# A change to a kernel

A Trainium2 kernel in raw Bass. Each change is traced through the code before it is run; then its result is given, and at the end why.

## The inputs

From the reference program:

~~~python
D_MODEL = 1024
BATCH = 1
SEQ = 256
DEPTH = 2
CHUNK = 64
Q_BLOCK = 128
N_A_LAYERS = DEPTH // 2
N_B_LAYERS = DEPTH - N_A_LAYERS
SSM_GROUP = 16
SSM_GROUPS = D_MODEL // SSM_GROUP
SSM_STATE = 64
DT_MIN = 0.001
DT_MAX = 0.1
N_HEADS = 16
QK_NOPE_DIM = 64
QK_ROPE_DIM = 32
V_HEAD_DIM = 64
Q_LORA_RANK = 256
KV_LORA_RANK = 256
ROPE_THETA = 10000.0
ATTN_SCALE = 1.0 / math.sqrt(QK_NOPE_DIM + QK_ROPE_DIM)
D_FF = ((8 * D_MODEL + 3 * 256 - 1) // (3 * 256)) * 256
EPS = 1e-6
HEAD_DIM = 64
MEM_LEN = 256
MEM_HEADS = 4
MEM_W = MEM_HEADS * HEAD_DIM
MIX_W = D_MODEL
BR_W = MIX_W - MEM_W
A_HEADS = BR_W // HEAD_DIM
B_HEADS = BR_W // (2 * HEAD_DIM)
LORA_W = 64
LORA_A = 64
N_A = DEPTH // 2
N_B = DEPTH - N_A
A_SHIFT = 3 * BR_W + LORA_W + LORA_A
A_IN = A_SHIFT + BR_W + 2 * MEM_W
B_IN = 2 * BR_W + 2 * MEM_W
NORM_EPS = 1e-6
LNX_EPS = 64e-5
_drawn_inputs = setup_inputs
def setup_inputs(seed=0):
    out = dict(first_inputs(seed))
    for name, value in second_inputs(seed + 1).items():
        if name != "x":
            out[name + "_2"] = value
    return out
def setup_inputs(seed=0):
    import zlib
    import numpy as np
    out = dict(_drawn_inputs(seed))
    spreads = {}
    factors = {'norm1_g': 7.839,
     'norm2_g': 2.709,
     's5_lam_re': 200.0,
     's5_b_glu': 8.0,
     'kv_ada_b': 3.423,
     'kv_norm_g': 8.0,
     'kv_a_norm_g': 8.0,
     'k_nope_norm_g': 8.0,
     'k_rope_norm_g': 8.0,
     'mla_q_norm_g': 8.0,
     'mla_q_nope_norm_g': 8.0,
     'mla_q_rope_norm_g': 8.0,
     'mem_norm_2': 8.0,
     'a_lnx_b_2': 22.008,
     'b_lam_k1_2': 25.53,
     'post_norm_2': 2.799,
     'a_w2_2': 8.0,
     'a_a0_2': 8.0,
     'a_a2_2': 3.308,
     'a_k_k_2': 8.0,
     'a_k_a_2': 8.0,
     'a_r_k_2': 2.908,
     'a_lnx_w_2': 8.0,
     'kv_norm_2': 8.0,
     'b_lam_q2_2': 2.921,
     'b_lam_k2_2': 32.109,
     'b_subln_2': 22.161}
    for name, (base, spread) in spreads.items():
        noise = np.random.default_rng([zlib.crc32(name.encode()), seed]).standard_normal(out[name].shape)
        drawn = base * np.exp(spread * noise) if base else spread * noise
        out[name] = __import__('jax').numpy.asarray(drawn.astype(out[name].dtype))
    for name, factor in factors.items():
        out[name] = (out[name] * factor).astype(out[name].dtype)
    return out
~~~

## The kernel

This version passes the check below. Parts that the changes do not touch are left out, as marked.

~~~python
from contextlib import ExitStack
import math
import numpy as np
import concourse.bass as bass
from concourse import mybir
F32 = mybir.dt.float32
I32 = mybir.dt.int32
ALU = mybir.AluOpType
ACT = mybir.ActivationFunctionType
AX_X = mybir.AxisListType.X
P = 128
T = 256
D = 1024
KC = D // P
FF = 2816
# ... lines 16 to 21 left out
BJ = 8
# ... lines 23 to 30 left out
MW = 256
# ... lines 32 to 36 left out
HB = 6
# ... lines 38 to 44 left out
RING = 4
PANEL = 2048
ARING = 2
EARLY = 20
WIDE = 20
HALF = 1024
ARENA = 30168
# ... lines 52 to 73 left out
    half = (p[:, None] // 64) == (p[None, :] // 64)
# ... lines 75 to 102 left out
        hi, lo = t[None, :], row[:, None]
# ... lines 104 to 108 left out
    bias = np.zeros((P, HB, 2, T), np.float32)
# ... lines 110 to 114 left out
    at, cols = {}, 0
    for n, a in parts.items():
        at[n] = (cols, a.shape[1])
        cols += a.shape[1]
    return at, np.concatenate([np.asarray(a, np.float32) for a in parts.values()], axis=1)
CONST_AT, CONSTANTS = shape_constants()
# ... lines 121 to 134 left out
    at, counts = {}, []
# ... lines 136 to 142 left out
def blocks_kernel(nc, a, constants, out):
    ctx = ExitStack()
    with ctx:
# ... lines 146 to 152 left out
        gains = sb("gains", 8 * KC)
# ... lines 154 to 157 left out
        ring = sb("ring", RING * PANEL)
        aring = sb("aring", ARING * PANEL)
        acc = sb("acc", PANEL)
# ... lines 161 to 165 left out
        def done(name):
            if name not in sems:
                sems[name] = ctx.enter_context(nc.semaphore(name))
            return sems[name]
        filled = [done(f"bank{b}_filled") for b in range(8)]
        emptied = [done(f"bank{b}_emptied") for b in range(8)]
        panel_landed = [done(f"panel{i}_landed") for i in range(2 * RING)]
# ... lines 173 to 183 left out
            def step(self):
                self.n += 1
                self.last = (done(self.name), self.n)
                return done(self.name), 1
            def signals(self, name):
                made[name] = made.get(name, 0) + 1
                self.last = (done(name), made[name])
                return done(name), 1
            def empties(self, key):
                b, n = use[key]
                self.last = (emptied[b], n)
                return emptied[b], 1
        def next_bank(key, pool="a"):
            b = POOLS[pool][turns[pool] % len(POOLS[pool])]
            turns[pool] += 1
            n = bank_uses[b]
            bank_uses[b] += 1
            use[key] = (b, n + 1)
            return emptied[b], n
        def fills(key):
            return filled[use[key][0]], 1
        def filled_at(key):
            b, n = use[key]
            return filled[b], n
        def emptied_at(key):
            b, n = use[key]
            return emptied[b], n
        def bank_of(key):
            return psum[:, use[key][0], :]
        def chunk_bank(key):
            return bank_of(key)[:, 0:NBR * CR].rearrange("p (i t) -> p i t", t=CR)
        def carve(base, n):
            return arena[:, base:base + n]
# ... lines 217 to 219 left out
        ident, ones, half = con("ident"), con("ones"), con("half")
        VEC_AT, VEC_N = vector_rows()
# ... lines 222 to 225 left out
        def cols(name, j, k):
            i, r, _ = VEC_AT[name]
            return vec[:, i * P + r + j:i * P + r + j + k]
        def ada_cols(layer, which):
            if layer == "kv":
                return ada[:, 96 + which * 8:96 + which * 8 + 8]
            return ada[:, layer * 48 + which * 8:layer * 48 + which * 8 + 8]
        ADA_BLOCKS = [(0, 0, PANEL), (0, PANEL, PANEL), (0, 2 * PANEL, HALF), (0, 2 * PANEL + HALF, HALF),
                      (1, 0, PANEL), ("kv", 0, PANEL), (1, PANEL, PANEL), (1, 2 * PANEL, PANEL)]
        ADA_PANELS = [(blk, ks) for blk, (_, _, n) in enumerate(ADA_BLOCKS)
# ... lines 236 to 238 left out
        xT3 = xT[:, :].rearrange("p (k t) -> p k t", t=T)
        hT3 = hT[:, :].rearrange("p (k t) -> p k t", t=T)
# ... lines 241 to 299 left out
        def ada_slot(i):
            if i < WIDE:
                return ADA_SLOTS[i], ADA_SLOTS[:i + 1].count(ADA_SLOTS[i])
            slot = i % ARING
            earlier = ADA_SLOTS.count(slot)
            return slot, earlier + (i - WIDE) // ARING + 1
        def ada_here(i):
            slot, turn_ = ada_slot(i)
# ... lines 308 to 318 left out
        def ada_taken(i):
            blk, ks = ADA_PANELS[i]
# ... lines 321 to 325 left out
        class Carver:
            def __init__(self, base=0):
                self.o = base
            def __call__(self, n):
                self.o += n
                assert self.o <= ARENA, self.o
                return carve(self.o - n, n)
        NGU = FF // P
        NDN = NGU // 2
        hid = carve(ARENA - FF // P * T, FF // P * T).rearrange("p (n t) -> p n t", t=T)
        m1 = Carver(2 * (2 * T + 2 * MW))
        h2 = m1(KC * T).rearrange("p (k t) -> p k t", t=T)
        raw_h = carve(m1.o - KC * T, KC * (T + 1)).rearrange("p (k t) -> p k t", t=T + 1)
        raw_a = aring[:, 0:KC * T].rearrange("p (k t) -> p k t", t=T)
        pair_sum = stat[:, :].rearrange("p (m t) -> p m t", t=T)[:, 0:4:3, :]
        square_sum = stat[:, 0:T]
        root_cols, rstd_cols = stat[:, T:T + 2], stat[:, T + 4:T + 6]
# ... lines 343 to 348 stand in the diff
        k_tok1, q_tok1 = [m1(2 * H1 * DQK).rearrange("p (b h n) -> p b h n", b=2, n=DQK) for _ in range(2)]
        v1 = m1(2 * D).rearrange("p (b n) -> p b n", n=D)
        HEADS_AT = m1.o
        qh = m1(H1 * T).rearrange("p (h t) -> p h t", t=T)
        kh = m1(H1 * T).rearrange("p (h t) -> p h t", t=T)
# ... lines 354 to 359 stand in the diff
        pos_f = m1(2)
        turned = m1(2 * H1 * DR).rearrange("p (m h n) -> p m h n", m=2, n=DR)
# ... lines 362 to 437 left out
        PLAN, at = [], 0
# ... lines 439 to 463 left out
        HEAD_LAG = 2
# ... lines 465 to 467 left out
        weights = []
        def in_columns(name, w, n_cols, order=None):
            rows_ = w.rearrange("(k p) n -> p k n", p=P)
# ... lines 471 to 477 stand in the diff
                if j < NDN:
                    for w in (wg, wu):
# ... lines 480 to 486 left out
        for ks in (slice(0, KVA_SPLIT), slice(KVA_SPLIT, KC)):
# ... lines 488 to 509 left out
        places += [carve(HEADS_AT + i * PANEL, PANEL) for i in range(RING)]
        order = list(range(2 * RING))
# ... lines 512 to 518 stand in the diff
            place.append(p)
            turn.append(len(uses[p]) + 1)
            before.append(uses[p][-1] if uses[p] else None)
            uses[p].append(i)
# ... lines 523 to 528 stand in the diff
        for blk, ks in ADA_PANELS:
            layer, at, n = ADA_BLOCKS[blk]
            ada_source.append(ada_w[layer][:, ks[0]:ks[-1] + 1, at:at + n])
        block = ctx.enter_context(nc.Block())
        @block.tensor
        def _(eng):
            pe = Program("tensor")
            def mm(dst, w, x, first=True, last=True):
                return eng.matmul(dst, w, x, start=first, stop=last)
            def panel():
                i = taken[0]
                taken[0] += 1
                return slot(i), (panel_landed[place[i]], 16 * turn[i])
# ... lines 542 to 798 left out
            def mean_of_sum(key, pool="a"):
                eng.wait_ge(*next_bank(key, pool))
                eng.wait_ge(done("square_sums"), SUMS.index(key) + 1)
                mm(bank_of(key)[:, 0:T], ones, square_sum).then_inc(*fills(key))
            def mean_columns(key, direct=(), pool="a"):
                eng.wait_ge(*next_bank(key, pool))
                ps = bank_of(key)
                for x, (sig, n, src) in enumerate((*direct, ("square_sums", SUMS.index(key) + 1, square_sum))):
                    eng.wait_ge(done(sig), n)
                    for b in range(2):
                        last = eng.matmul(ps[:, b:b + 1], src[:, b * P:(b + 1) * P], ones[:, 0:1],
                                          start=x == 0 and b == 0, stop=x == len(direct), skip_group_check=True)
                last.then_inc(*fills(key))
            def spread_rstd(key):
                eng.wait_ge(done("rstd_columns"), COLUMN_NORMS.index(key) + 1)
                ps = bank_of(key)
                for b in range(2):
                    last = mm(ps[:, T + b * P:T + (b + 1) * P], rstd_cols[:, b:b + 1].to_broadcast([P, P]), ident)
                last.then_inc(*pe.signals("rstd_spread"))
            def project(name, x, n_cols, chunks=KC, ready=None, pool="a", order=None):
                order = order or range((n_cols + 255) // 256)
                for i in order:
                    m = min(256, n_cols - 256 * i)
                    w, landed = panel()
                    eng.wait_ge(*landed)
# ... lines 824 to 826 left out
                    for j in range(m // P):
                        for k in range(chunks):
                            if ready and i == order[0] and j == 0:
# ... lines 830 to 835 stand in the diff
                def down(j):
                    w, landed = panel()
                    eng.wait_ge(*landed)
                    for kk in range(2):
# ... lines 840 to 843 left out
                        for c in range(KC):
# ... lines 845 to 847 left out
                            if j == NDN - 1 and kk == 1 and c % 2:
                                last.then_inc(*fills(("dn", l, c // 2)))
                    if j < NDN - 1:
                        last.then_inc(*pe.signals("down_used"))
                for j in range(NDN):
                    g, landed = panel()
                    eng.wait_ge(*landed)
# ... lines 855 to 885 stand in the diff
                    if j:
                        down(j - 1)
                down(NDN - 1)
            def attend(at, steps):
# ... lines 890 to 903 left out
                def values(p):
# ... lines 905 to 908 left out
                    for kb in range(2):
                        for r in range(2):
                            last = eng.matmul(ps[r * HD:(r + 1) * HD, 0:P], at.value(p, r, kb),
                                              at.turned[:, p % 2, r, kb * P:(kb + 1) * P], start=kb == 0, stop=kb == 1,
                                              skip_group_check=True)
# ... lines 914 to 936 left out
            def memory_kv(l):
                project(("k_mem", l), memn[l], MW, ready=("memn_ready", KC * l), pool="b")
                w, landed = panel()
# ... lines 940 to 1007 left out
            vw, landed = panel()
            eng.wait_ge(*landed)
            def v_mem_part(i):
                b, ks = i // 4, range(2 * (i % 4), 2 * (i % 4) + 2)
# ... lines 1012 to 1035 left out
            for t in range(H1 + HEAD_LAG + 1):
# ... lines 1037 to 1049 left out
                if t > HEAD_LAG + 1 and t % 2 == 0:
                    pair = (t - HEAD_LAG - 2) // 2
                    for h in (2 * pair, 2 * pair + 1):
                        eng.wait_ge(*emptied_at(("pt1", h)))
                    eng.wait_ge(*next_bank(("o1", pair), "b"))
                    ps = bank_of(("o1", pair))
                    for b, lo, keys in ((0, 0, slice(0, T)), (1, P, slice(T, 3 * P))):
                        for r in range(2):
                            h = 2 * pair + r
                            last = eng.matmul(ps[r * DV:(r + 1) * DV, lo:T], v1[:, b, h * DV:(h + 1) * DV],
                                              head_t[:, h % 4, keys], start=b == 0, stop=b == 1, skip_group_check=True)
# ... lines 1061 to 1067 stand in the diff
            ps = bank_of(("a_in", A_ORDER[0])).rearrange("p (m t) -> p m t", t=T)
            for j in range(2):
                for k in range(KC):
                    if j == 0:
                        eng.wait_ge(done(f"raw_ready{k % 2}"), KC + k // 2 + 1)
# ... lines 1073 to 1126 left out
            BESIDE = {1: ("k_tok", k7, con7("eye64")), 2: ("v_tok", v7, con7("centre"))}
# ... lines 1128 to 1428 left out
            for i in range(4):
                w, landed = panel()
# ... lines 1431 to 1448 left out
        def _(sp):
# ... lines 1450 to 1479 left out
            for m, x in enumerate(groups):
                sp.dma_start(group_rows[:, m, :], x.rearrange("(g q) -> g q", q=P5)).then_inc(done("groups_landed"), 16)
            load_vectors((1, 2))
# ... lines 1483 to 1489 stand in the diff
                if place[i] >= RING:
                    key = weights[i][2]
                    sp.wait_ge(*filled_at(("gt", 3) if key[1] == 0 else ("s1", H1 - 1)))
                sp.dma_start(slot(i), weights[i][0]).then_inc(panel_landed[place[i]], 16)
            for i in range(2):
                sp.wait_ge(*emptied_at(("kernT", i)))
# ... lines 1496 to 1513 left out
        def _(eng):
            v = Program("vector")
            V = nc.vector
            def tt(dst, x, y, op):
                return V.tensor_tensor(dst, x, y, op)
            def ts(dst, x, s1, s2, op0, op1=ALU.bypass):
                return V.tensor_scalar(dst, x, s1, s2, op0, op1)
            def stt(dst, x, s, y, op0, op1):
                return V.scalar_tensor_tensor(dst, x, s, y, op0, op1)
            ada_next = [EARLY]
            def ada_panel():
                i = ada_next[0]
                ada_next[0] += 1
                blk, ks = ADA_PANELS[i]
                n = ADA_BLOCKS[blk][2]
                slot, turn_ = ada_slot(i)
# ... lines 1530 to 1560 left out
            def sum_squares(sig, base, pairs, src=sq3, last=3):
                for pair in pairs:
                    eng.wait_ge(done(sig), base + pair + 1)
                    if pair == 1:
                        tt(pair_sum, src[:, 0:2, :], src[:, 2:4, :], ALU.add).then_inc(*v.step())
                    else:
                        eng.wait_ge(*v.last)
                        tt(pair_sum, pair_sum, src[:, 2 * pair:2 * pair + 2, :], ALU.add).then_inc(*v.step())
                if pairs[-1] == last:
                    eng.wait_ge(*v.last)
                    tt(square_sum, pair_sum[:, 0, :], pair_sum[:, 1, :], ALU.add).then_inc(*v.signals("square_sums"))
# ... lines 1572 to 1768 left out
            V.tensor_copy(raw_h[:, :, T], ada_cols(0, 3)).then_inc(*v.signals("raw_shift"))
# ... lines 1770 to 1789 left out
                return bank_of(key)[:, T:2 * T]
            def scale_chunks(dst, gain, sig, chunks=KC, src=xT3, by=rstd):
# ... lines 1792 to 1814 stand in the diff
                    eng.wait_ge(*filled_at(("dn", l, c // 2)))
# ... lines 1816 to 1825 stand in the diff
                        eng.wait_ge(*emptied_at(("s", at.name, p, r)))
                    V.reciprocal(soft2[:, 2, 2 * p:2 * p + 2], soft2[:, 1, 2 * p:2 * p + 2]).then_inc(*v.step())
# ... lines 1828 to 1848 left out
            V.tensor_copy(rstd, inverse_columns(("ms", 1))).then_inc(*v.empties(("ms", 1)))
# ... lines 1850 to 1865 left out
            V.tensor_copy(pos_f, pos_i.bitcast(I32)).then_inc(*v.empties(("ms", 2)))
# ... lines 1867 to 1970 left out
            for t in range(H1 + HEAD_LAG + 1):
# ... lines 1972 to 1985 left out
                if t > HEAD_LAG and (t - HEAD_LAG - 1) % 2:
                    pair = (t - HEAD_LAG - 1) // 2
# ... lines 1988 to 1990 left out
            V.tensor_copy(raw_h[:, :, T], ada_cols(1, 3)).then_inc(*v.signals("raw_shift"))
            for c in range(KC):
# ... lines 1993 to 1996 left out
                if c % 2:
                    eng.wait_ge(*v.last)
                    ts(raw_h[:, c, 0:T], xT3[:, c, :], g[:, c:c + 1], None, ALU.mult).then_inc(*v.signals("raw_ready1"))
                if c in (5, 7):
                    sum_squares("squares", 8, (c // 2 - 1,))
# ... lines 2002 to 2009 stand in the diff
            ts(keep_k, cols("a_k_a_2", 0, 6), -1.0, 1.0, ALU.mult, ALU.add).then_inc(*v.step())
            inverse_root(("ms", 4))
# ... lines 2012 to 2278 left out
        def _(eng):
            s = Program("scalar")
            def act(dst, x, f, **k):
                return eng.activation(dst, x, f, **k)
# ... lines 2283 to 2411 left out
            for i in range(4):
# ... lines 2413 to 2418 left out
                for k in (2 * i, 2 * i + 1):
                    eng.wait_ge(done("x_ready"), k + 1)
                    act(raw_h[:, k, 0:T], xT3[:, k, :], ACT.Identity, scale=gains[:, k:k + 1])\
# ... lines 2422 to 2434 stand in the diff
                    if r == 3:
                        act(raw_a[:, 2 * pair, :], xT3[:, 2 * pair, :], ACT.Identity,
                            scale=cols("pre_norm_2", 0, KC)[:, 2 * pair:2 * pair + 1]).then_inc(*s.signals("raw_ready0"))
                    act(sq[:, pair * 2 * T:(pair + 1) * 2 * T], xT[:, pair * 2 * T:(pair + 1) * 2 * T], ACT.Square)\
                        .then_inc(*s.signals("squares"))
# ... lines 2440 to 2447 left out
            def shift(dst, layer, which, base):
                for k in range(KC):
# ... lines 2450 to 2455 stand in the diff
                    .then_inc(*s.signals("silu_ready"))
                extra(0)
                for c in range(1, NGU):
                    eng.wait_ge(*filled_at(("gu", l, c)))
                    ps = bank_of(("gu", l, c))
                    act(hid[:, c, :], ps[:, 0:T], ACT.Silu).then_inc(*s.signals("silu_ready"))
                    extra(c)
# ... lines 2463 to 2500 left out
            for pair in range(4):
                two = slice(2 * pair, 2 * pair + 2)
# ... lines 2503 to 2575 left out
            for t in range(H1 + HEAD_LAG):
                if t < H1:
                    if t >= 4:
                        eng.wait_ge(*filled_at(("pt1", t - 4)))
                    for u, lo, hi in ((2 * t, 0, P), (2 * t + 1, P, 3 * P)):
                        eng.wait_ge(done("max_mla"), 2 * t + 2)
                        act(head_p[:, t % 4, lo:hi], bank_of(("s1", t))[:, lo:hi], ACT.Exp, bias=soft[:, 0, u:u + 1],
                            accum_out=soft[:, 1, u:u + 1]).then_inc(*(s.empties(("s1", t)) if lo else s.step()))
                if t >= HEAD_LAG:
                    h = t - HEAD_LAG
                    eng.wait_ge(*filled_at(("pt1", h)))
                    if h >= 4:
                        eng.wait_ge(*filled_at(("o1", h // 2 - 2)))
                    act(head_t[:, h % 4, :], bank_of(("pt1", h))[:, 0:3 * P], ACT.Copy).then_inc(*s.empties(("pt1", h)))
# ... lines 2590 to 2597 stand in the diff
                for i in panels:
                    key, pos = ("a_in", i), A_ORDER.index(i)
                    eng.wait_ge(*(filled_at(key) if pos else emptied_at(key)))
# ... lines 2601 to 2856 left out
~~~

## The check

Each version is built for the chip and then run in the instruction-level simulator with its race detector on. The run must end, and the outputs must be finite and agree with the reference within bounds. A version can fail by a data race, a semaphore race, a deadlock, NaN or inf, wrong values, a read of memory that it has not written, or a refusal by the build. The simulator fills memory that was never written with NaN and refuses most reads of bytes that still belong to an earlier tile.

## Change 1, to the kernel above

~~~diff
--- before.py
+++ after.py
@@ -343,6 +343,11 @@
         SUMS = [("ms", 1), ("ms", 2), "ms_mem", ("ms", 3), ("ms", 4), ("ms_out", 0), ("ms", 5)]
         COLUMN_NORMS = [("ms", 1), ("ms", 2), ("ms_out", 0)]
         a9 = stat[:, 0:2 * T].rearrange("p (m t) -> p m t", t=T)
+        halves = Carver(m1.o + KC)
+        sums = halves(4 * 3 * HALF // 2)
+        h_sums = halves(KC * T).rearrange("p (x k t) -> p x k t", x=4, t=P)
+        first_sum, third_sum = [[halves(T).rearrange("p (m t) -> p m t", t=P) for _ in range(2)] for _ in range(2)]
+        up_rows = [halves(2 * T).rearrange("p (m t) -> p m t", t=T) for _ in range(2)]
         latent = [m1(2 * T).rearrange("p (k t) -> p k t", t=T) for _ in range(2)]
         latent_tok = [m1(2 * RKV).rearrange("p (b n) -> p b n", n=RKV) for _ in range(2)]
         krope_tok = m1(2 * DR).rearrange("p (b n) -> p b n", n=DR)
@@ -354,6 +359,8 @@
         k_sq = kh[:, :, :].rearrange("p h t -> p (h t)")[:, 0:2 * H1 * DN].rearrange("p (b h n) -> p b h n", b=2, n=DN)
         q_sq = qh[:, :, :].rearrange("p h t -> p (h t)")[:, 0:2 * H1 * DQK].rearrange("p (b h n) -> p b h n", b=2, n=DQK)
         o1 = m1(KC * T).rearrange("p (k t) -> p k t", t=T)
+        hid_sums = [acc[:, 0:12 * P], carve(m1.o - KC * T, 12 * P), aring[:, KC * T:KC * T + 9 * P]]
+        hid_sums = [x.rearrange("p (x j t) -> p x j t", x=3, t=P) for x in hid_sums]
         gain_rows = m1(2 * DQK).rearrange("p (m n) -> p m n", n=DQK)
         angle = m1(4 * DR).rearrange("p (m b n) -> p m b n", b=2, n=DR // 2)
         pos_i = m1(2)
@@ -471,7 +478,28 @@
             for i in order or range((n_cols + 255) // 256):
                 m = min(256, n_cols - 256 * i)
                 weights.append((rows_[:, :, 256 * i:256 * i + m], (rows_.shape[1], m), (*name, i)))
+        HALVED = (1,)
+        DOWN_PANELS = 3
+        UNITS = NDN - 1 + DOWN_PANELS * KC // 2
+        gate_up_at, down_at = {}, {}
+        def down_pairs(q):
+            return range(4 * q, min(4 * q + 4, NDN))
+        def swiglu_halves(l):
+            wg, wu = [a[x][l].rearrange("(k p) n -> p k n", p=P) for x in ("ffn_w_gate", "ffn_w_up")]
+            wd = a["ffn_w_down"][l].rearrange("(k p) n -> p k n", p=P)
+            for j in range(NDN):
+                gate_up_at[l, j] = len(weights)
+                for w in (wg, wu):
+                    weights.append((w[:, :, j * 256:(j + 1) * 256], (KC, 256), ("p7", l, j) if j else ("gu", l, 1)))
+            for i in range(KC // 2):
+                for q in range(DOWN_PANELS):
+                    ks = [2 * x for x in down_pairs(q)]
+                    down_at[l, DOWN_PANELS * i + q] = len(weights)
+                    weights.append((wd[:, ks[0]:ks[-1] + 2, i * 256:(i + 1) * 256], (2 * len(ks), 256),
+                                    ("half", l, DOWN_PANELS * i + q)))
         def swiglu_weights(l):
+            if l in HALVED:
+                return swiglu_halves(l)
             wg, wu = [a[x][l].rearrange("(k p) n -> p k n", p=P) for x in ("ffn_w_gate", "ffn_w_up")]
             wd = a["ffn_w_down"][l].rearrange("(j k p) n -> j p k n", k=2, p=P)
             for j in range(NDN + 1):
@@ -512,7 +540,7 @@
         uses = [[] for _ in places]
         place, turn, before = [], [], []
         for i, (_, _, key) in enumerate(weights):
-            wide = key[0] in ("gu", "down", "dn")
+            wide = key[0] in ("gu", "down", "dn", "p7", "half")
             p = next(p for p in order if wide or p < RING)
             order.remove(p)
             order.append(p)
@@ -523,6 +551,30 @@
         def slot(i):
             shape = weights[i][1]
             return places[place[i]][:, 0:shape[0] * shape[1]].rearrange("p (k n) -> p k n", n=shape[1])
+        def landed_at(i):
+            return panel_landed[place[i]], 16 * turn[i]
+        def silu_base(l):
+            return sum(NDN + 1 if x in HALVED else NGU for x in range(l))
+        def copy_of(l, j):
+            return (NDN - 1 + KC // 2) * HALVED.index(l) + j
+        def nth_of(l, j):
+            return (NDN - 1) * HALVED.index(l) + j - 1
+        def unit_of(l, j):
+            return UNITS * HALVED.index(l) + j - 1
+        def down_unit(l, d):
+            return UNITS * HALVED.index(l) + NDN - 1 + d
+        def panels_used(l, d):
+            n, (i, q) = DOWN_PANELS - 1, divmod(d, DOWN_PANELS)
+            return n * (KC // 2 * HALVED.index(l) + i) + q + 1
+        def unit_sums(j):
+            return sums[:, (j - 1) % 2 * 3 * HALF:((j - 1) % 2 + 1) * 3 * HALF].rearrange("p (x k n) -> p x k n", x=3, n=256)
+        def down_sums(d):
+            n = 3 * HALF // 2
+            return sums[:, d % 4 * n:(d % 4 + 1) * n].rearrange("p (x k n) -> p x k n", x=3, n=P)
+        def hid_pair(js):
+            return hid[:, 2 * js[0]:2 * js[-1] + 2, :].rearrange("p (j r) t -> p j r t", r=2)
+        def hid_sum(x, js):
+            return hid_sums[js[0] // 4][:, x, js[0] % 4:js[-1] % 4 + 1, :]
         ada_w = {l: a["ada_w"][l].rearrange("(k p) n -> p k n", p=P) for l in range(2)}
         ada_w["kv"] = a["kv_ada_w"].rearrange("(k p) n -> p k n", p=P)
         ada_source = []
@@ -830,6 +882,107 @@
                                 eng.wait_ge(done(ready[0]), ready[1] + k + 1)
                             last = mm(ps[:, j, :], w[:, k, j * P:(j + 1) * P], x[:, k, :], k == 0, k == chunks - 1)
                     last.then_inc(*fills(key))
+            def first_chunks(l, h_base, g, u):
+                eng.wait_ge(done("raw_shift"), l + 1)
+                for key, w in ((("gate0", l), g), (("gu", l, 0), u)):
+                    eng.wait_ge(*next_bank(key))
+                    ps = bank_of(key)
+                    for k in range(KC):
+                        if w is g:
+                            eng.wait_ge(done(f"raw_ready{k % 2}"), KC // 2 * l + k // 2 + 1)
+                        last = mm(ps[:, 0:T + 1], w[:, k, 0:P], raw_h[:, k, :], k == 0, k == KC - 1)
+                        if w is u and l == 0 and k == 1:
+                            mean_columns(("ms", 1))
+                        if w is u and l == 0 and k == 3:
+                            spread_rstd(("ms", 1))
+                    last.then_inc(*fills(key))
+                    if w is g and l:
+                        mean_of_sum(("ms", 3))
+                eng.wait_ge(*next_bank(("gu", l, 1)))
+                ps = bank_of(("gu", l, 1)).rearrange("p (m t) -> p m t", t=T)
+                for i, w in enumerate((g, u)):
+                    for k in range(KC):
+                        if i == 0:
+                            eng.wait_ge(done("h_ready"), h_base + k + 1)
+                        last = mm(ps[:, i, :], w[:, k, P:2 * P], hT3[:, k, :], k == 0, k == KC - 1)
+                last.then_inc(*fills(("gu", l, 1)))
+            def swiglu_of_halves(l, h_base):
+                g, landed = panel()
+                eng.wait_ge(*landed)
+                u, landed = panel()
+                eng.wait_ge(*landed)
+                first_chunks(l, h_base, g, u)
+                def multiply(key, w, x, first=True):
+                    ps = bank_of(key)
+                    for m in range(2):
+                        for k in range(KC // 2):
+                            last = eng.matmul(ps[:, m * P:(m + 1) * P], w[:, k, m * P:(m + 1) * P], x[:, k, :],
+                                              start=first and m == 0 and k == 0, stop=k == KC // 2 - 1,
+                                              skip_group_check=True)
+                    return last
+                lo, hi = slice(0, KC // 2), slice(KC // 2, KC)
+                t1, t2, t3, t4 = [h_sums[:, x] for x in range(4)]
+                for j in range(1, NDN):
+                    g, landed = panel()
+                    eng.wait_ge(*landed)
+                    u, landed = panel()
+                    eng.wait_ge(*landed)
+                    n, nth, pool = unit_of(l, j), nth_of(l, j), "ab"[j % 2]
+                    s1, s2, s4 = [unit_sums(j)[:, x] for x in range(3)]
+                    p1, p6, p7, p5 = [(x, l, j) for x in ("p1", "p6", "p7", "p5")]
+                    eng.wait_ge(*next_bank(p1, pool))
+                    multiply(p1, g[:, lo], hT3[:, lo, 0:P]).then_inc(*pe.signals("half_products"))
+                    eng.wait_ge(done("weights_combined"), 4 * n + 2)
+                    if j == 1:
+                        eng.wait_ge(done("tokens_combined"), 28 * HALVED.index(l) + 3)
+                    eng.wait_ge(*next_bank(p6, pool))
+                    multiply(p6, s2, t2).then_inc(*fills(p6))
+                    eng.wait_ge(done("weights_combined"), 4 * n + 3)
+                    eng.wait_ge(*next_bank(p7, pool))
+                    multiply(p7, u[:, lo], t3).then_inc(*pe.signals("half_products"))
+                    eng.wait_ge(*next_bank(p5, pool))
+                    multiply(p5, s1, t1).then_inc(*pe.signals("half_products"))
+                    eng.wait_ge(done("first_copied"), copy_of(l, j))
+                    multiply(p1, g[:, hi], hT3[:, hi, 0:P], False).then_inc(*fills(p1))
+                    eng.wait_ge(done("weights_combined"), 4 * n + 4)
+                    eng.wait_ge(done("halves_read"), 2 * nth + 2)
+                    multiply(p5, s4, hT3[:, hi, P:T], False).then_inc(*fills(p5))
+                    if j == 1:
+                        eng.wait_ge(done("tokens_combined"), 28 * HALVED.index(l) + 4)
+                    eng.wait_ge(done("halves_read"), 2 * nth + 1)
+                    multiply(p7, u[:, hi], t4, False).then_inc(*fills(p7))
+                for i in range(KC // 2):
+                    dp, dn = ("dp", l, i), ("dn", l, i)
+                    eng.wait_ge(*next_bank(dp))
+                    eng.wait_ge(*next_bank(dn, "b"))
+                    px, py = [bank_of(x).rearrange("p (x t) -> p x t", t=P) for x in (dp, dn)]
+                    for q in range(DOWN_PANELS):
+                        js = down_pairs(q)
+                        d = DOWN_PANELS * i + q
+                        w, landed = panel()
+                        eng.wait_ge(*landed)
+                        w = w.rearrange("p (j r) n -> p j r n", r=2)
+                        hp = hid_pair(js)
+                        s1, s2, s4 = [down_sums(d)[:, x] for x in range(3)]
+                        t1, t2, t4 = [hid_sum(x, js) for x in range(3)]
+                        def multiply(to, at, w, x):
+                            for jj in range(len(js)):
+                                last = eng.matmul(to[:, at, :], w[:, jj], x[:, jj], start=q == 0 and jj == 0 and at == 0,
+                                                  stop=q == DOWN_PANELS - 1 and jj == len(js) - 1, skip_group_check=True)
+                            return last
+                        if i == 0:
+                            eng.wait_ge(done("tokens_combined"), 28 * HALVED.index(l) + 4 + 8 * (q + 1))
+                        multiply(px, 0, w[:, :, 0, 0:P], hp[:, :, 0, 0:P])
+                        eng.wait_ge(done("weights_combined"), 4 * down_unit(l, d) + 4)
+                        multiply(px, 1, s2, t2)
+                        multiply(px, 2, w[:, :, 0, P:2 * P], hp[:, :, 0, P:T])
+                        last = multiply(px, 3, s1, t1)
+                        if q == DOWN_PANELS - 1:
+                            last.then_inc(*fills(dp))
+                        multiply(py, 0, w[:, :, 1, 0:P], hp[:, :, 1, 0:P])
+                        multiply(py, 1, s4, hp[:, :, 1, P:T])
+                        last = multiply(py, 2, w[:, :, 1, P:2 * P], t4)
+                        last.then_inc(*(fills(dn) if q == DOWN_PANELS - 1 else pe.signals("down_panel")))
             def swiglu(l, h_base, extra):
                 dn_free = [next_bank(("dn", l, i), "b") for i in range(4)]
                 dn = [bank_of(("dn", l, i)).rearrange("p (m t) -> p m t", t=T) for i in range(4)]
@@ -855,31 +1008,13 @@
                     u, landed = panel()
                     eng.wait_ge(*landed)
                     if j == 0:
-                        eng.wait_ge(done("raw_shift"), l + 1)
-                        for key, w in ((("gate0", l), g), (("gu", l, 0), u)):
-                            eng.wait_ge(*next_bank(key))
-                            ps = bank_of(key)
-                            for k in range(KC):
-                                if w is g:
-                                    eng.wait_ge(done(f"raw_ready{k % 2}"), KC // 2 * l + k // 2 + 1)
-                                last = mm(ps[:, 0:T + 1], w[:, k, 0:P], raw_h[:, k, :], k == 0, k == KC - 1)
-                                if w is u and l == 0 and k == 1:
-                                    mean_columns(("ms", 1))
-                                if w is u and l == 0 and k == 3:
-                                    spread_rstd(("ms", 1))
-                            last.then_inc(*fills(key))
-                            if w is g and l:
-                                mean_of_sum(("ms", 3))
-                    for m in range(2):
+                        first_chunks(l, h_base, g, u)
+                    for m in range(2) if j else ():
                         c = 2 * j + m
-                        if c == 0:
-                            continue
                         eng.wait_ge(*next_bank(("gu", l, c)))
                         ps = bank_of(("gu", l, c)).rearrange("p (m t) -> p m t", t=T)
                         for i, w in enumerate((g, u)):
                             for k in range(KC):
-                                if c == 1 and i == 0:
-                                    eng.wait_ge(done("h_ready"), h_base + k + 1)
                                 last = mm(ps[:, i, :], w[:, k, m * P:(m + 1) * P], hT3[:, k, :], k == 0, k == KC - 1)
                         last.then_inc(*fills(("gu", l, c)))
                     extra(j)
@@ -1061,7 +1196,7 @@
                     last.then_inc(*fills(("o1", pair)))
             eng.wait_ge(*emptied_at(("o1", H1 // 2 - 1)))
             project("wo1", o1, D)
-            swiglu(1, 3 * KC, lambda j: None)
+            swiglu_of_halves(1, 3 * KC)
             w, landed = panel()
             eng.wait_ge(*landed)
             eng.wait_ge(*next_bank(("a_in", A_ORDER[0])))
@@ -1483,7 +1618,11 @@
             def load(i):
                 if before[i] is not None:
                     key = weights[before[i]][2]
-                    if key[0] == "down":
+                    if key[0] == "half":
+                        i, q = divmod(key[2], DOWN_PANELS)
+                        last = q == DOWN_PANELS - 1
+                        sp.wait_ge(*(filled_at(("dn", key[1], i)) if last else (done("down_panel"), panels_used(*key[1:]))))
+                    elif key[0] == "down":
                         sp.wait_ge(done("down_used"), (NDN - 1) * key[1] + key[2] + 1)
                     else:
                         sp.wait_ge(*filled_at(key))
@@ -1792,23 +1931,174 @@
                 for k in range(chunks):
                     stt(dst[:, k, :], src[:, k, :], gain[:, k:k + 1], by, ALU.mult, ALU.mult)\
                         .then_inc(*v.signals(sig))
-            def swiglu(l, extra):
+            def combine_tokens(l, h_base):
+                eng.wait_ge(done("h_ready"), h_base + KC)
+                b11, b12, b21, b22 = [hT3[:, k:k + KC // 2, t:t + P] for k in (0, KC // 2) for t in (0, P)]
+                t1, t2, t3, t4 = [h_sums[:, x] for x in range(4)]
+                tt(t1, b12, b11, ALU.subtract).then_inc(*v.signals("tokens_combined"))
+                one = v.last
+                tt(t3, b22, b12, ALU.subtract).then_inc(*v.signals("tokens_combined"))
+                eng.wait_ge(*one)
+                tt(t2, b22, t1, ALU.subtract).then_inc(*v.signals("tokens_combined"))
+                eng.wait_ge(*v.last)
+                tt(t4, b21, t2, ALU.subtract).then_inc(*v.signals("tokens_combined"))
+            def combine_weights(l, j, part):
+                lo, hi = slice(0, KC // 2), slice(KC // 2, KC)
+                at, n = gate_up_at[l, j], unit_of(l, j)
+                g, u = slot(at), slot(at + 1)
+                s1, s2, s4 = [unit_sums(j)[:, x] for x in range(3)]
+                if part == 1:
+                    eng.wait_ge(*landed_at(at + 1))
+                    tt(s1, u[:, lo], u[:, hi], ALU.add).then_inc(*v.signals("weights_combined"))
+                elif part == 2:
+                    eng.wait_ge(*landed_at(at))
+                    eng.wait_ge(done("weights_combined"), 4 * n + 1)
+                    tt(s2, s1, g[:, lo], ALU.subtract).then_inc(*v.signals("weights_combined"))
+                elif part == 3:
+                    tt(u[:, lo], g[:, lo], u[:, lo], ALU.subtract).then_inc(*v.signals("weights_combined"))
+                else:
+                    eng.wait_ge(done("weights_combined"), 4 * n + 2)
+                    tt(s4, g[:, hi], s2, ALU.subtract).then_inc(*v.signals("weights_combined"))
+            def combine_down(l, d):
+                n = len(down_pairs(d % DOWN_PANELS))
+                w = slot(down_at[l, d]).rearrange("p (j r) n -> p j r n", r=2)
+                a11, a12, a21, a22 = [w[:, :, r, m:m + P] for m in (0, P) for r in range(2)]
+                s1, s2, s4 = [down_sums(d)[:, x, 0:n] for x in range(3)]
+                eng.wait_ge(*landed_at(down_at[l, d]))
+                if d >= 4:
+                    i, q = divmod(d - 4, DOWN_PANELS)
+                    if q < DOWN_PANELS - 1:
+                        eng.wait_ge(done("down_panel"), panels_used(l, d - 4))
+                    else:
+                        eng.wait_ge(*filled_at(("dn", l, i)))
+                tt(s1, a21, a22, ALU.add).then_inc(*v.signals("weights_combined"))
+                one = v.last
+                tt(a21, a11, a21, ALU.subtract).then_inc(*v.signals("weights_combined"))
+                eng.wait_ge(*one)
+                tt(s2, s1, a11, ALU.subtract).then_inc(*v.signals("weights_combined"))
+                eng.wait_ge(*v.last)
+                tt(s4, a12, s2, ALU.subtract).then_inc(*v.signals("weights_combined"))
+            hid_done = [None]
+            def combine_hidden(js):
+                h = hid_pair(js)
+                b11, b12, b21, b22 = [h[:, :, r, t:t + P] for r in range(2) for t in (0, P)]
+                t1, t2, t4 = [hid_sum(x, js) for x in range(3)]
+                eng.wait_ge(*hid_done[0])
+                tt(t1, b12, b11, ALU.subtract).then_inc(*v.signals("tokens_combined"))
+                one = v.last
+                tt(b12, b22, b12, ALU.subtract).then_inc(*v.signals("tokens_combined"))
+                eng.wait_ge(*one)
+                tt(t2, b22, t1, ALU.subtract).then_inc(*v.signals("tokens_combined"))
+                eng.wait_ge(*v.last)
+                tt(t4, b21, t2, ALU.subtract).then_inc(*v.signals("tokens_combined"))
+            def first_chunks(l, between):
                 columns = gains[:, 7 * KC:7 * KC + 2]
                 eng.wait_ge(*filled_at(("gate0", l)))
                 V.tensor_copy(columns[:, 0:1], bank_of(("gate0", l))[:, T:T + 1]).then_inc(*v.step())
                 tt(hid[:, 0, :], bank_of(("gate0", l))[:, 0:T], rstd, ALU.mult).then_inc(*v.empties(("gate0", l)))
+                between(0)
                 eng.wait_ge(*filled_at(("gu", l, 0)))
                 V.tensor_copy(columns[:, 1:2], bank_of(("gu", l, 0))[:, T:T + 1]).then_inc(*v.step())
                 tt(stat[:, 0:T], bank_of(("gu", l, 0))[:, 0:T], rstd, ALU.mult).then_inc(*v.step())
                 eng.wait_ge(*v.last)
-                eng.wait_ge(done("silu_ready"), l * NGU + 1)
+                eng.wait_ge(done("silu_ready"), silu_base(l) + 1)
                 stt(hid[:, 0, :], stat[:, 0:T], columns[:, 1:2], hid[:, 0, :], ALU.add, ALU.mult)\
                     .then_inc(*v.empties(("gu", l, 0)))
-                extra(0)
-                for c in range(1, NGU):
+                between(1)
+                eng.wait_ge(*filled_at(("gu", l, 1)))
+                eng.wait_ge(done("silu_ready"), silu_base(l) + 2)
+                tt(hid[:, 1, :], hid[:, 1, :], bank_of(("gu", l, 1))[:, T:2 * T], ALU.mult)\
+                    .then_inc(*v.empties(("gu", l, 1)))
+            def swiglu_of_halves(l, h_base, behind):
+                def between(c):
+                    if c == 0:
+                        combine_weights(l, 1, 1)
+                        combine_weights(l, 1, 2)
+                    else:
+                        combine_tokens(l, h_base)
+                        combine_weights(l, 1, 3)
+                        combine_weights(l, 1, 4)
+                        combine_weights(l, 2, 1)
+                first_chunks(l, between)
+                half_0, half_1 = slice(0, P), slice(P, T)
+                for j in range(1, NDN):
+                    nth, two = nth_of(l, j), slice(2 * j, 2 * j + 2)
+                    p1, p6, p7, p5 = [(x, l, j) for x in ("p1", "p6", "p7", "p5")]
+                    u2, u3, up = first_sum[j % 2], third_sum[j % 2], up_rows[j % 2]
+                    def ps(key):
+                        return bank_of(key)[:, 0:T].rearrange("p (m t) -> p m t", t=P)
+                    if j < NDN - 1:
+                        combine_weights(l, j + 1, 2)
+                    eng.wait_ge(done("first_copied"), copy_of(l, j))
+                    eng.wait_ge(*filled_at(p6))
+                    tt(u2, ps(p6), u2, ALU.add).then_inc(*v.empties(p6))
+                    two_ready = v.last
+                    if j < NDN - 1:
+                        combine_weights(l, j + 1, 3)
+                    else:
+                        combine_down(l, 0)
+                    eng.wait_ge(*two_ready)
+                    eng.wait_ge(done("half_products"), 3 * nth + 2)
+                    tt(u3, ps(p7), u2, ALU.add).then_inc(*v.signals("halves_read"))
+                    eng.wait_ge(*v.last)
+                    eng.wait_ge(done("half_products"), 3 * nth + 3)
+                    tt(up[:, :, half_1], ps(p5), u3, ALU.add).then_inc(*v.signals("halves_read"))
+                    if j < NDN - 1:
+                        combine_weights(l, j + 1, 4)
+                    else:
+                        combine_down(l, 1)
+                    if j % 2 == 0:
+                        combine_hidden([j - 2, j - 1])
+                    eng.wait_ge(*filled_at(p5))
+                    tt(hid[:, two, half_1], ps(p5), u2, ALU.add).then_inc(*v.empties(p5))
+                    if j < NDN - 2:
+                        combine_weights(l, j + 2, 1)
+                    eng.wait_ge(*filled_at(p7))
+                    tt(up[:, :, half_0], ps(p7), u3, ALU.add).then_inc(*v.empties(p7))
+                    eng.wait_ge(*v.last)
+                    eng.wait_ge(*emptied_at(p1))
+                    eng.wait_ge(done("silu_ready"), silu_base(l) + 2 + j)
+                    tt(hid[:, two, :], hid[:, two, :], up, ALU.mult).then_inc(*v.step())
+                    hid_done[0] = v.last
+                combine_hidden([NDN - 1])
+                def down_outputs(i):
+                    dp, dn = ("dp", l, i), ("dn", l, i)
+                    px, py = [bank_of(x).rearrange("p (x t) -> p x t", t=P) for x in (dp, dn)]
+                    u2, u3 = first_sum[i % 2], third_sum[i % 2]
+                    out0, out1 = up_rows[i % 2][:, 0, :], up_rows[i % 2][:, 1, :]
+                    eng.wait_ge(done("first_copied"), copy_of(l, NDN + i))
+                    tt(u2[:, 1], px[:, 1], u2[:, 0], ALU.add).then_inc(*v.step())
+                    eng.wait_ge(*v.last)
+                    tt(u3[:, 0], px[:, 2], u2[:, 1], ALU.add).then_inc(*v.step())
+                    three = v.last
+                    tt(u3[:, 1], px[:, 3], u2[:, 1], ALU.add).then_inc(*v.step())
+                    eng.wait_ge(*three)
+                    tt(out1[:, half_1], px[:, 3], u3[:, 0], ALU.add).then_inc(*v.empties(dp))
+                    eng.wait_ge(*filled_at(dn))
+                    tt(out1[:, half_0], py[:, 2], u3[:, 0], ALU.add).then_inc(*v.step())
+                    tt(out0[:, half_0], py[:, 0], u2[:, 0], ALU.add).then_inc(*v.step())
+                    tt(out0[:, half_1], py[:, 1], u3[:, 1], ALU.add).then_inc(*v.empties(dn))
+                    for c, x in ((2 * i, out0), (2 * i + 1, out1)):
+                        eng.wait_ge(*v.last)
+                        stt(xT3[:, c, :], x, ada_cols(l, 5)[:, c:c + 1], xT3[:, c, :], ALU.mult, ALU.add)\
+                            .then_inc(*v.signals("down_added"))
+                    eng.wait_ge(*v.last)
+                    behind(i)
+                combine_down(l, 2)
+                combine_down(l, 3)
+                ahead = 4
+                for i in range(KC // 2):
+                    for d in range(ahead, min(3 * i + 6, DOWN_PANELS * KC // 2)):
+                        combine_down(l, d)
+                    ahead = 3 * i + 6
+                    down_outputs(i)
+            def swiglu(l, extra):
+                first_chunks(l, lambda c: extra(0) if c else None)
+                extra(1)
+                for c in range(2, NGU):
                     eng.wait_ge(*filled_at(("gu", l, c)))
                     ps = bank_of(("gu", l, c))
-                    eng.wait_ge(done("silu_ready"), l * NGU + c + 1)
+                    eng.wait_ge(done("silu_ready"), silu_base(l) + c + 1)
                     tt(hid[:, c, :], hid[:, c, :], ps[:, T:2 * T], ALU.mult).then_inc(*v.empties(("gu", l, c)))
                     extra(c)
                 for c in range(KC):
@@ -1816,10 +2106,6 @@
                     ps = bank_of(("dn", l, c // 2)).rearrange("p (m t) -> p m t", t=T)
                     stt(xT3[:, c, :], ps[:, c % 2, :], ada_cols(l, 5)[:, c:c + 1], xT3[:, c, :], ALU.mult, ALU.add)\
                         .then_inc(*(v.empties(("dn", l, c // 2)) if c % 2 else v.step()))
-                    if l and c % 2:
-                        eng.wait_ge(*v.last)
-                        ts(raw_a[:, c, :], xT3[:, c, :], cols("pre_norm_2", 0, KC)[:, c:c + 1], None, ALU.mult)\
-                            .then_inc(*v.signals("raw_ready1"))
             def attend(at, steps):
                 def normalize(p):
                     for r in range(2):
@@ -2002,8 +2288,14 @@
             sum_squares("squares", 8, (3,))
             inverse_root(("ms", 3))
             scale_chunks(hT3, g, "h_scaled")
-            swiglu(1, lambda c: None)
-            sum_squares("squares", 12, (1, 2, 3))
+            def begin_recurrent(i):
+                c = 2 * i + 1
+                ts(raw_a[:, c, :], xT3[:, c, :], cols("pre_norm_2", 0, KC)[:, c:c + 1], None, ALU.mult)\
+                    .then_inc(*v.signals("raw_ready1"))
+                if i > 1:
+                    sum_squares("squares", 12, (i - 1,))
+            swiglu_of_halves(1, 3 * KC, begin_recurrent)
+            sum_squares("squares", 12, (3,))
             keep = columns2[:, 0:19]
             ts(keep, cols("a_shift_mu_2", 0, 19), -1.0, 1.0, ALU.mult, ALU.add).then_inc(*v.step())
             keep_k = columns2[:, 19:25]
@@ -2422,13 +2714,17 @@
                         .then_inc(*s.signals(f"raw_ready{k % 2}"))
                 act(sq[:, i * 2 * T:(i + 1) * 2 * T], xT[:, i * 2 * T:(i + 1) * 2 * T], ACT.Square)\
                     .then_inc(*s.signals("squares"))
-            def squares(r):
+            def squares(r, ahead=lambda pair: None):
                 for pair in range(4):
+                    ahead(pair)
                     if r >= len(UPDATES):
                         eng.wait_ge(done("post_added"), KC * (r - len(UPDATES)) + 2 * (pair + 1))
                     else:
                         key = UPDATES[r]
-                        eng.wait_ge(*emptied_at((*key, pair)))
+                        if key[0] == "dn" and key[1] in HALVED:
+                            eng.wait_ge(done("down_added"), KC * HALVED.index(key[1]) + 2 * pair + 2)
+                        else:
+                            eng.wait_ge(*emptied_at((*key, pair)))
                     if r == 2:
                         act(raw_h[:, 2 * pair, 0:T], xT3[:, 2 * pair, :], ACT.Identity,
                             scale=gains[:, 2 * pair:2 * pair + 1]).then_inc(*s.signals("raw_ready0"))
@@ -2450,6 +2746,26 @@
                     eng.wait_ge(done("h_scaled"), base + k + 1)
                     act(dst[:, k, :], dst[:, k, :], ACT.Identity, bias=ada_cols(layer, which)[:, k:k + 1])\
                         .then_inc(*s.signals("h_ready"))
+            def swiglu_of_halves(l):
+                eng.wait_ge(*emptied_at(("gate0", l)))
+                act(hid[:, 0, :], hid[:, 0, :], ACT.Silu, bias=gains[:, 7 * KC:7 * KC + 1])\
+                    .then_inc(*s.signals("silu_ready"))
+                eng.wait_ge(*filled_at(("gu", l, 1)))
+                act(hid[:, 1, :], bank_of(("gu", l, 1))[:, 0:T], ACT.Silu).then_inc(*s.signals("silu_ready"))
+                for j in range(1, NDN):
+                    nth, two = nth_of(l, j), slice(2 * j, 2 * j + 2)
+                    p1, p5 = ("p1", l, j), ("p5", l, j)
+                    ps = bank_of(p1)[:, 0:T].rearrange("p (m t) -> p m t", t=P)
+                    eng.wait_ge(done("half_products"), 3 * nth + 1)
+                    act(first_sum[j % 2], ps, ACT.Copy).then_inc(*s.signals("first_copied"))
+                    eng.wait_ge(*filled_at(p1))
+                    act(hid[:, two, 0:P], ps, ACT.Silu).then_inc(*s.empties(p1))
+                    eng.wait_ge(*emptied_at(p5))
+                    act(hid[:, two, P:T], hid[:, two, P:T], ACT.Silu).then_inc(*s.signals("silu_ready"))
+            def copy_down(l, i):
+                key = ("dp", l, i)
+                eng.wait_ge(*filled_at(key))
+                act(first_sum[i % 2][:, 0, :], bank_of(key)[:, 0:P], ACT.Copy).then_inc(*s.signals("first_copied"))
             def swiglu(l, extra=lambda c: None):
                 eng.wait_ge(*emptied_at(("gate0", l)))
                 act(hid[:, 0, :], hid[:, 0, :], ACT.Silu, bias=gains[:, 7 * KC:7 * KC + 1])\
@@ -2590,8 +2906,8 @@
             squares(2)
             root(("ms", 3))
             shift(hT3, 1, 3, 3 * KC)
-            swiglu(1)
-            squares(3)
+            swiglu_of_halves(1)
+            squares(3, lambda pair: copy_down(1, pair))
             root(("ms", 4))
             eng.wait_ge(done("shift_clear"), 1)
             def shift_panels(panels):
~~~

### Trace

1. Hunks in order.
   - Carvers: `sums`, `h_sums`, `first_sum`, `third_sum`, `up_rows` from `m1.o + KC`; `hid_sums` in `acc`, the `o1` area and `aring`.
   - Weight list: layer 1 becomes 22 gate/up panels plus 12 panels keyed `("half", 1, d)`, all wide (8 places).
   - Helpers for counts and slices.
   - Tensor: `first_chunks` factored out; `swiglu_of_halves` uses banks p1, p6, p7, p5 per unit in pools a/b, then `dp`/`dn`.
   - SP: `load` gains a `"half"` branch.
   - Vector: sums of tokens, weights and hidden rows, plus `down_outputs`; `raw_ready1` and `squares` move into `begin_recurrent`.
   - Scalar: `first_copied`, the Silu calls, `copy_down`; `squares` waits `down_added`.

2. Space. `raw_h` starts at m1.o−2048 and is 8·257 = 2056 long, so it ends at m1.o+8, exactly where `halves` starts. `halves` takes 6144+2048+1024+1024 = 10240. From m1.o = 4096 it ends at 14344. With H1 = 16 and DQK = 96, HEADS_AT is 4096+1024+1024+64+6144+2048 = 14400, so the extra panel places are not touched. The places end at 22592, where `o1` starts; `hid_sums[1]` ends at 24128 and `hid` starts at 30168−5632 = 24536. The `aring` piece ends at 3200 of 4096, above `raw_a`. These fit.

3. Weight-sum counts. Vector issues, for j=1, parts 1 and 2 (counts 1, 2), then 3, 4, and part 1 of j=2 (5). Trip j=1 adds 6, 7, 8, 9. PE waits `4 * n + 2`, `+3`, `+4` with n = j−1, which match. At j=9 no part 1 is added; at j=10 the down units begin at n=10, count 41. Does part 1 of j+2 overwrite `s1` while PE reads it? Vector has passed `filled_at(p5)` of trip j, whose matmuls end the use of `s1` and `s4`. That closes.

4. Hidden sums. `combine_hidden` runs at j=2,4,6,8,10 and once after the loop, six calls of four increments, so 28 with the first four. PE waits 12, 20, 28 for q=0,1,2: pairs 0–3, 4–7, 8–10. Each matches. `hid_done[0]` is set in trip 1 before its first use in trip 2.

5. Algebra of gate/up, with a11=g[lo], a12=g[hi], a21=u[lo], a22=u[hi]. The sums are S1=a21+a22, S2=S1−a11, S3=a11−a21, S4=a12−S2, t1=b12−b11, t2=b22−t1, t3=b22−b12, t4=b21−t2. `u2` = P1+P6 and `u3` = P7+u2. Upper right: bank p5 gains S4·b22 and is added to `u2`, which is right. Lower right: P5+u3, right.
   Lower left: `multiply(p7, u[:, hi], t4, False)` has no `start`, so by the Trainium skill's PSUM page the matmul adds where the bit is set. Bank p7 then holds P7 + a22·t4. The line `tt(up[:, :, half_0], ps(p7), u3, ALU.add)` adds `u3`, which already contains P7. Expanding, P1+P6+P7+a22·t4 = a21·b11+a22·b21 is the wanted product, so the line leaves an additional P7 = (g_lo−u_lo)(b22−b12). This has the size of the answer, in tokens 0–127 of chunks 2–21. It is a wrong value if the run reaches the end.

6. Down algebra. Here `py[:, 2]` holds a22·t4 alone, added to `u3[:, 0]` = P7+U2, which is right. `u3[:, 1]` = P5+U2 with `py[:, 1]` = S4·b22 gives the upper right. `out1[:, half_1]` = P5+u3[0] is right. The one `start` in each bank clears its bits and later columns overwrite at first touch. This closes.

7. SP `load(i)`. The new branch says `i, q = divmod(key[2], DOWN_PANELS)`. Does the later code still need the argument `i`? After the branch come `if place[i] >= RING:` and `sp.dma_start(slot(i), weights[i][0]).then_inc(panel_landed[place[i]], 16)`, in the same function. The name is rebound, so a load whose place was last used by half panel d sends panel d//3 of the whole list to that early panel's place, and signals that place's semaphore.

8. Which loads take that branch? Among others half panels 8 to 11: wide panels rotate over eight places and there are 12 half panels, so these follow half panels 0 to 3. Load of d=8, 9, 10 becomes i=0; load of d=11 becomes i=1. `order = list(range(2 * RING))` as printed makes `place[0]`=0 and `place[1]`=1 (lines 512–518 take the first legal entry). So d=8, 9 and 10 all write place 0 and increment `panel_landed[0]`.

9. What holds place 0 then? Non-wide panels use only places 0–3, so if at least four of them precede layer 1's panels since the last wide one, as the MLA projections do, places 4–7 come first in `order`. Twenty-two gate/up panels put d=0,1 on the last two of the rotation (22 mod 8 = 6), d=2–5 on places 4–7, d=6,7 on the other two of 0–3, and d=8,9 again on the places of d=0,1. Place 0 therefore holds d=0, 1, 6 or 7.
   - Holding d=1: the load for d=8 waits only `down_panel` 1, for d=0, while PE still has d=1 to read.
   - Holding d=6 or 7: the load lands over a panel just issued and not yet consumed.
   - Holding d=0: the d=8 write is legal in place, but the d=9 load then writes place 0 after waiting only for d=1. Nothing waits for the d=8 transfer or its readers.
   The Trainium skill's DMA page says two DMAs on one queue are not ordered, and that only the full semaphore count shows a landing. In each case two accesses to place 0 are unordered. Two transfers also share `panel_landed[0]`, so a wait on it can be met by mixed increments.

10. The end of the same fault: d=10 and d=11 belong to places 4–7, whose `panel_landed` never receives their 16. Vector in `combine_down(l, 10)` and PE in `panel()` would wait forever. That hang is certain if nothing stops the run earlier.

11. Remaining waits. `first_copied` is 1 to 10 and then 11 to 14 for `NDN + i`, which matches. Scalar `copy_down(pair)` precedes the `down_added` wait of the same pair, so no cycle forms there. `begin_recurrent(2)` needs `squares` 14, which scalar gives after pair 1. `silu_base(1)` = 22 is unchanged.

12. Weighing. The rebound `i` in `load` is the first fault met, before any output exists. Its first effect is a DMA into place 0 while another panel there is still landing or being read; the hang on places 4–7 comes a few loads later, and the doubled P7 would show only at the end. A data race is forecast, with the hang the main alternative and a semaphore race on `panel_landed[0]` after it.

Verdict before the run: it fails with a data race (chance of passing: 2 in 100).

### Result

The version failed with a data race.

~~~text
RaceCondition: Single-core race (core 0)
WRITE(ring) without proper synchronization with prior op WRITE(ring) that updates panel0_landed to 208, but this WRITE only waited on panel0_landed >= 192. Both are SDMA packets (numbered per (queue, engine) ring, over the whole run, in the order their producers registered them): prior is packets on HWDGE queue of SP (qSPDynamicHW) engines 0,1,2,3,4,5,6,7,8,9,10,11,12,13,14,15 (#136 on engine 0); current is packets on HWDGE queue of SP (qSPDynamicHW) engines 0,1,2,3,4,5,6,7,8,9,10,11,12,13,14,15 (#137 on engine 0): same ring (engine 0), but no packet from #136 up to (not including) #137 carrie [cut]
Prior Instruction I-6272 :  SP DMACopy wait:S[bank2_filled]>=37 out=[dt.float32@ring_set:[[8192, 128], [256, 8], [1, 256]]] in=[dt.float32@in_ffn_w_down_set+3932672:[[1024, 128], [131072, 8], [1, 256]]] queue=qSPDynamicHW mode=Copy oob_is_err=True cce_op=AluOpType.bypass single_packet=False ant_dge_precooked=True  update:S[panel0_landed]+=16
Current Instruction I-6274 :  SP DMACopy wait:S[down_panel]>=1 out=[dt.float32@ring_set:[[8192, 128], [256, 8], [1, 256]]] in=[dt.float32@in_s5_w_glu_set:[[1024, 128], [131072, 8], [1, 256]]] queue=qSPDynamicHW mode=Copy oob_is_err=True cce_op=AluOpType.bypass single_packet=False ant_dge_precooked=True  update:S[panel0_landed]+=16
~~~

## Trying a fix

Steps 7 to 9: I-6272 loads half panel d=7 into place 0 (`panel0_landed` to 208); I-6274 should load d=8, but rebound `i` is 0, hence `s5_w_glu` after `down_panel` 1. A separate name cures it. Step 5's `u3` and an unwaited `u3[:, 1]` are mended too.

~~~diff
--- before.py
+++ after.py
@@ -1620,7 +1620,7 @@
                     key = weights[before[i]][2]
                     if key[0] == "half":
-                        i, q = divmod(key[2], DOWN_PANELS)
+                        group, q = divmod(key[2], DOWN_PANELS)
                         last = q == DOWN_PANELS - 1
-                        sp.wait_ge(*(filled_at(("dn", key[1], i)) if last else (done("down_panel"), panels_used(*key[1:]))))
+                        sp.wait_ge(*(filled_at(("dn", key[1], group)) if last else (done("down_panel"), panels_used(*key[1:]))))
                     elif key[0] == "down":
                         sp.wait_ge(done("down_used"), (NDN - 1) * key[1] + key[2] + 1)
@@ -2055,5 +2055,5 @@
                         combine_weights(l, j + 2, 1)
                     eng.wait_ge(*filled_at(p7))
-                    tt(up[:, :, half_0], ps(p7), u3, ALU.add).then_inc(*v.empties(p7))
+                    tt(up[:, :, half_0], ps(p7), u2, ALU.add).then_inc(*v.empties(p7))
                     eng.wait_ge(*v.last)
                     eng.wait_ge(*emptied_at(p1))
@@ -2073,5 +2073,5 @@
                     three = v.last
                     tt(u3[:, 1], px[:, 3], u2[:, 1], ALU.add).then_inc(*v.step())
-                    eng.wait_ge(*three)
+                    eng.wait_ge(*v.last)
                     tt(out1[:, half_1], px[:, 3], u3[:, 0], ALU.add).then_inc(*v.empties(dp))
                     eng.wait_ge(*filled_at(dn))
~~~

Each load keeps its own panel, place and semaphore, so d=8 to 11 land where their readers wait. Bank p7 already holds P7, so adding `u2` gives the lower-left product; `u2` is rewritten only after trip j+1 empties p5. Waiting for the second `u3` write covers the later reads. The main risks are another unwaited access that the first race hid, and a clash of `acc` or `aring` with left-out users. Chance of passing: 66 in 100.

The patched version passed the check.

The pass confirms that the separate name `group` cures the fault; the patched version was not run on a chip. The `u2` and `v.last` hunks were not tested alone. `v.last` adds a little order: `out1[:, half_1]` now also waits for `u3[:, 1]`, which it does not read. "only after trip j+1 empties p5" fails at j=10: no trip 11 exists, and `copy_down` writes there once `dp` is filled.

## Why change 1 failed

Within one ring a later write is not ordered after an earlier write. On SP's queue, as here, only a wait for the earlier transfer's full count, or for something that follows it, separates them. The message shows this, and the Trainium skill's DMA page agrees. Before the change no branch of `load` rebound `i`, so the wait and the transfer concerned one place. A chip would be harmed too: foreign weights can overwrite a panel, and d=8 never reaches its place (not run).

The trace in hindsight. The forecast was right, and by the real cause. Steps 7 and 8 decided it; the result settles step 9's open cases: place 0 held d=7. Steps 8 and 9 rested partly on left-out lines, and the message bears them out.

Step 10 was not reached.

Step 6's algebra is right, but it missed that `u3[:, 1]` is read in `out0[:, half_1]` with only `three` waited for; the patched version waits for `v.last` there. Step 5's doubled P7 is right by the code (not run); the patched version adds `u2` instead.

To carry over. When a new branch is added inside a function that emits a DMA afterwards, check whether it rebinds an argument that the later slot and semaphore lookups still use. Then compute which panel, place and count the first load through that branch really gets.
